# A change to a kernel

A Trainium2 kernel in raw Bass. Each change is traced through the code before it is run; then its result is given, and at the end why.

## The inputs

From the reference program:

~~~python
D_MODEL = 1024
BATCH = 1
SEQ = 256
DEPTH = 2
D_FF = 2816
D_MIX = D_MODEL
POOL_CH = D_MIX // 2
POOL_WINDOWS = (2, 4, 8, 16)
POOL_GROUPS = len(POOL_WINDOWS)
POOL_GC = POOL_CH // POOL_GROUPS
CONV_CH = D_MIX - POOL_CH
CONV_WIDTH = 31
AB_IN = POOL_CH + 2 * CONV_CH
SGU_CH = D_MIX
SGU_HEADS = 8
SGU_HC = SGU_CH // SGU_HEADS
CHUNK = 128
N_EVEN = (DEPTH + 1) // 2
N_ODD = DEPTH // 2
EPS = 1e-6
kernel_name = "hybrid_pool_conv_sgu_macaron"
_drawn_inputs = setup_inputs
def setup_inputs(seed: int = 0) -> dict:
    key = jax.random.key(seed)
    ks = iter(jax.random.split(key, 32))
    def nrm(shape, scale):
        return jax.random.normal(next(ks), shape, jnp.float32) * scale
    def gain(shape):
        return 1.0 + nrm(shape, 0.05)
    return {
        "x": nrm((BATCH, SEQ, D_MODEL), 1.0),
        "ffn1_norm": gain((DEPTH, D_MODEL)),
        "ffn1_w_in": nrm((DEPTH, D_MODEL, 2 * D_FF), D_MODEL ** -0.5),
        "ffn1_w_out": nrm((DEPTH, D_FF, D_MODEL), D_FF ** -0.5),
        "mix_norm": gain((DEPTH, D_MODEL)),
        "ffn2_norm": gain((DEPTH, D_MODEL)),
        "ffn2_w_in": nrm((DEPTH, D_MODEL, 2 * D_FF), D_MODEL ** -0.5),
        "ffn2_w_out": nrm((DEPTH, D_FF, D_MODEL), D_FF ** -0.5),
        "ab_w_in": nrm((N_EVEN, D_MODEL, AB_IN), D_MODEL ** -0.5),
        "pool_w": nrm((N_EVEN, POOL_GROUPS, POOL_GC, POOL_GC), POOL_GC ** -0.5),
        "pool_b": nrm((N_EVEN, POOL_GROUPS, POOL_GC), 0.02),
        "pool_scale": 0.5 + nrm((N_EVEN, POOL_CH), 0.05),
        "conv_w": nrm((N_EVEN, CONV_WIDTH, CONV_CH), CONV_WIDTH ** -0.5),
        "conv_b": nrm((N_EVEN, CONV_CH), 0.02),
        "conv_ln_g": gain((N_EVEN, CONV_CH)),
        "conv_ln_b": nrm((N_EVEN, CONV_CH), 0.02),
        "ab_w_out": nrm((N_EVEN, D_MIX, D_MODEL), D_MIX ** -0.5),
        "sgu_w_in": nrm((N_ODD, D_MODEL, 2 * SGU_CH), D_MODEL ** -0.5),
        "sgu_ln_g": gain((N_ODD, SGU_CH)),
        "sgu_ln_b": nrm((N_ODD, SGU_CH), 0.02),
        "sgu_w": nrm((N_ODD, SGU_HEADS, CHUNK, CHUNK), CHUNK ** -0.5),
        "sgu_b": 1.0 + nrm((N_ODD, SGU_HEADS, CHUNK), 0.05),
        "sgu_w_out": nrm((N_ODD, SGU_CH, D_MODEL), SGU_CH ** -0.5),
        "final_norm": gain((D_MODEL,)),
    }
def setup_inputs(seed=0):
    import zlib
    import numpy as np
    out = dict(_drawn_inputs(seed))
    spreads = {}
    factors = {'pool_b': 7.805,
     'conv_b': 3.172,
     'conv_ln_b': 6.462,
     'sgu_ln_g': 3.727,
     'sgu_ln_b': 8.0,
     'sgu_b': 3.485}
    for name, (base, spread) in spreads.items():
        noise = np.random.default_rng([zlib.crc32(name.encode()), seed]).standard_normal(out[name].shape)
        drawn = base * np.exp(spread * noise) if base else spread * noise
        out[name] = __import__('jax').numpy.asarray(drawn.astype(out[name].dtype))
    for name, factor in factors.items():
        out[name] = (out[name] * factor).astype(out[name].dtype)
    return out
~~~

## The kernel

This version passes the check below. Parts that the changes do not touch are left out, as marked.

~~~python
from contextlib import ExitStack
import concourse.bass as bass
from concourse import mybir
ALU = mybir.AluOpType
ACT = mybir.ActivationFunctionType
F32 = mybir.dt.float32
F32R = mybir.dt.float32r
I32 = mybir.dt.int32
# ... lines 9 to 15 stand in the diff
RAW = 3
RING = 6
def at(count, per, i):
    return count if i is None else i * per + count
def hybrid_trunk(nc, x, ffn1_norm, ffn1_w_in, ffn1_w_out, mix_norm, ffn2_norm, ffn2_w_in, ffn2_w_out,
                 ab_w_in, pool_w, pool_b, pool_scale, conv_w, conv_b, conv_ln_g, conv_ln_b, ab_w_out,
                 sgu_w_in, sgu_ln_g, sgu_ln_b, sgu_w, sgu_b, sgu_w_out, final_norm, out):
    _, T, D = x.shape
    TT = T // P
    KD = D // P
    FF = ffn1_w_out.shape[1]
# ... lines 27 to 29 left out
    TAPS = conv_w.shape[1]
    CT = CONV_CH // P
    G = len(POOL_WINDOWS)
    HEADS = sgu_w.shape[1]
    HALF = D // 2
# ... lines 35 to 37 left out
    stages = [("ffn", ffn1_w_in[0], ffn1_w_out[0], ffn1_norm[0]), ("mix0", None, None, mix_norm[0]),
              ("ffn", ffn2_w_in[0], ffn2_w_out[0], ffn2_norm[0]),
              ("ffn", ffn1_w_in[1], ffn1_w_out[1], ffn1_norm[1]), ("mix1", None, None, mix_norm[1]),
              ("ffn", ffn2_w_in[1], ffn2_w_out[1], ffn2_norm[1])]
    gains = [s[3] for s in stages] + [final_norm]
# ... lines 43 to 46 left out
    base, fill0, ffn0, unit0, gated0 = [0], [0], [0], [0], [0]
    for kind, *_ in stages:
        base.append(base[-1] + slabs_of[kind])
        fill0.append(fill0[-1] + banks_of[kind])
        ffn0.append(ffn0[-1] + (STEPS if kind == "ffn" else 0))
        unit0.append(unit0[-1] + units_of[kind])
        gated0.append(gated0[-1] + gated_of[kind])
# ... lines 54 to 60 stand in the diff
            order += ["taps", "columns"]
        if kind == "mix0":
            order += [("pooled", 0), ("pooled", 1), ("pool", 0), ("pool", 1), "var", "spread"]
        if kind == "mix1":
            order += [("spatial_w", 0), ("spatial_w", 1)] + [("spatial", j) for j in range(4)]
    small = {name: n for n, name in enumerate(order)}
    with ExitStack() as ctx:
        def sb(name, shape, dt=F32):
            return ctx.enter_context(nc.sbuf_tensor(name, shape, dt))
        def sem(name):
            return ctx.enter_context(nc.semaphore(name))
        raw = sb("raw", [P, RAW, SLAB])
        w_hi = sb("w_hi", [P, RING, SLAB], F32R)
        w_lo = sb("w_lo", [P, RING, SLAB], F32R)
        xres = sb("xres", [P, TT, D])
        xs = sb("xs", [P, TT, D])
        xn_hi = sb("xn_hi", [P, KD, T], F32R)
        xn_lo = sb("xn_lo", [P, KD, T], F32R)
        act_hi = sb("act_hi", [P, KD, T], F32R)
        act_lo = sb("act_lo", [P, KD, T], F32R)
        sgh = sb("sgh", [P, 2, 2, T])
        gain = sb("gain", [P, 2, D])
        scratch = sb("scratch", [P, 6144])
# ... lines 84 to 89 stand in the diff
        minus_half = sb("minus_half", [P, TT])
        cnt_i = sb("cnt_i", [P, 16], I32)
        share = sb("share", [P, G, 16])
        pool_bias = sb("pool_bias", [P, G])
        warm = sb("warm", [P, 1])
# ... lines 95 to 99 left out
        CONSTS = 11
        ga = ctx.enter_context(nc.psum_tensor("ga", [P, 2, T], F32))
        ub = ctx.enter_context(nc.psum_tensor("ub", [P, 2, T], F32))
        row = [b[:, :, :].rearrange("p a b -> p (a b)") for b in (ga, ub)]
        acc = [[ctx.enter_context(nc.psum_tensor(f"acc{t}{h}", [P, HALF], F32)) for h in range(2)]
               for t in range(TT)]
        tp = [ctx.enter_context(nc.psum_tensor(f"tp{b}", [P, 512], F32)) for b in range(2)]
# ... lines 107 to 122 left out
        y = xs[:, 0, :].rearrange("p (c t) -> p c t", c=CT)
        yc = xs[:, 1, :].rearrange("p (c t) -> p c t", c=CT)
        sq = sgh[:, :, :, :].rearrange("p a b t -> p (a b) t")
# ... lines 126 to 131 stand in the diff
        uT = scratch[:, 0:KD * T].rearrange("p (k t) -> p k t", k=KD)
        ln_g = scratch[:, 2048:2048 + D]
        ln_b = scratch[:, 3072:3072 + D]
# ... lines 135 to 148 stand in the diff
        first_out = sem("first_out")
        first_rows = sem("first_rows")
        gated = sem("gated")
        hidden_full = sem("hidden_full")
        ga_free = sem("ga_free")
        ub_free = sem("ub_free")
        h_hi_done = sem("h_hi_done")
        h_done = sem("h_done")
        consts = sem("consts")
# ... lines 158 to 160 left out
        x_ready = sem("x_ready")
        ms_ready = sem("ms_ready")
        eps_ready = sem("eps_ready")
        rstd_ready = sem("rstd_ready")
        xs_ready = sem("xs_ready")
        small_full = sem("small_full")
        small_free = sem("small_free")
        xn_hi_ready = sem("xn_hi_ready")
# ... lines 169 to 189 left out
        scaled = [sem(f"scaled{h}") for h in range(2)]
# ... lines 191 to 193 left out
        def _(sp):
            def load(n, dst, src, i=None):
                if n >= RAW or i is not None:
                    sp.wait_ge(lo_split, at(n - RAW + 1, RING, i))
                for a in range(2):
                    sp.dma_start(dst(raw[:, n % RAW, :])[a], src[a]).then_inc(raw_landed[n % RAW], 16)
# ... lines 200 to 203 left out
            def load_in(n, w, o, i=None):
                src = in_view(w)[:, :, o:o + WIDTH]
                load(n, lambda slab: whole(slab, WIDTH), (src[:, 0:KD // 2], src[:, KD // 2:]), i)
            def load_out(n, w, c, i=None):
                src = out_view(w)[:, c, :]
                load(n, lambda slab: whole(slab, D), (src[:, 0:1], src[:, 1:2]), i)
            def load_rows(n, w, half, o, i=None):
                src = in_view(w)[:, 4 * half:4 * half + 4]
                def columns(slab):
                    both = slab.rearrange("p (c n) -> p c n", n=WIDE)
# ... lines 214 to 221 stand in the diff
                    .then_inc(gain_landed[k % 2], 16)
            def in_view(w):
                return w.rearrange("(c p) n -> p c n", p=P)
            def out_view(w):
                return w.rearrange("(c p) n -> p c n", p=P)
            def pair(o, other, i=None):
# ... lines 228 to 244 stand in the diff
                            for a in range(2):
                                load_rows(n + a, w_in, a, pair(s * WIDTH, FF, i), run)
                            load_out(n + 2, w_out, bass.ds(i * 4 + 2 * (s - 1), 2), run)
                    turn(0, None)
                    if k == 0:
                        sp.dma_start(pw, pool_w[0].rearrange("g c d -> c g d")).then_inc(mix0_landed, 16)
                        sp.dma_start(tap_rows, conv_w[0]).then_inc(mix0_landed, 16)
# ... lines 252 to 255 left out
                        for r, src in enumerate(rows):
                            sp.dma_start(col_rows[r * CT:(r + 1) * CT, :], src).then_inc(mix0_landed, 16)
# ... lines 258 to 286 left out
                else:
# ... lines 288 to 292 left out
                    sp.wait_ge(slab_used, b)
# ... lines 294 to 298 left out
            for t in range(TT):
                for h in range(2):
                    sp.wait_ge(scaled[h], t + 1)
                    sp.dma_start(out[0, t * P:(t + 1) * P, h * HALF:(h + 1) * HALF],
                                 xs[:, t, h * HALF:(h + 1) * HALF]).then_inc(out_landed, 16)
# ... lines 304 to 320 stand in the diff
                for lo, hi in ((0, 2), (2, 3)):
                    part = window[:, :, lo:hi, :].rearrange("p g b t -> p g (b t)")
                    pool.affine_select(out=part, in_=part, compare_op=ALU.is_ge, fill=0.0, base=0,
                                       pattern=[[0, G], [1, (hi - lo) * P]], channel_multiplier=-1)\
# ... lines 325 to 341 left out
            def root(lo, hi):
# ... lines 343 to 345 left out
                pool.tensor_tensor(rstd[:, lo:hi], ms_eps[:, lo:hi], minus_half[:, lo:hi], ALU.pow)\
                    .then_inc(rstd_ready, 1)
            for k in range(len(stages) + 1):
# ... lines 349 to 352 left out
                kind = stages[k][0] if k < len(stages) else None
                if kind == "mix0":
                    root(0, TT)
                if kind == "mix1":
                    pool.wait_ge(spatial_landed, 16)
                    pool.affine_select(out=spatial_w, in_=spatial_w, compare_op=ALU.is_ge, fill=0.0, base=0,
                                       pattern=[[0, HEADS], [-1, P]], channel_multiplier=1)\
                        .then_inc(mask_ready, 1)
                    root(0, TT)
# ... lines 362 to 376 stand in the diff
                    split(nxt)
# ... lines 378 to 398 stand in the diff
                    act.wait_ge(x_ready, 4 * (last - 1) + 2 * t + h + 1)
                    c, o = slice(h * HALF, (h + 1) * HALF), (2 * t + h) * HALF
                    act.activation(scratch[:, o:o + HALF], xres[:, t, c], ACT.Square, scale=float(D) ** -0.5,
                                   accum_out=ms[:, t, h:h + 1]).then_inc(ms_ready, 1)
                act.wait_ge(gained, 2 * t + 2)
                act.wait_ge(rstd_ready, ROOTS - 1 + t)
                act.activation(xs[:, t, HALF:], xs[:, t, HALF:], ACT.Copy, scale=rstd[:, t:t + 1])\
                    .then_inc(scaled[1], 1)
            def gate(n, f, func, i=None, per=2):
                act.wait_ge(slab_used, at(n + 1, RING, i))
# ... lines 409 to 445 stand in the diff
                    n = b + 2 + 3 * (STEPS - 3)
# ... lines 447 to 454 stand in the diff
                        n += 2
                elif kind == "mix0":
                    gate_rows(0, b, r, f, ACT.Sigmoid)
# ... lines 458 to 460 left out
                    act.wait_ge(small_full, n + 1)
                    act.wait_ge(consts, CONSTS)
                    act.activation(conv_in[:, 0:2, LEAD:], tp[n % 2][:, :].rearrange("p (j t) -> p j t", j=2),
                                   ACT.Copy).then_inc(small_free, 1)
# ... lines 465 to 525 left out
                else:
# ... lines 527 to 537 left out
                    for j in range(4):
                        bank, free = ((ga, ga_free), (ub, ub_free))[j % 2]
                        act.wait_ge(slab_used, b + 5 + j)
                        act.activation(uT[:, 2 * j:2 * j + 2, :], bank[:, :, :], ACT.Gelu).then_inc(free, 1)
# ... lines 542 to 551 left out
        def _(dve):
            nxt = 0
            steps = 0
# ... lines 555 to 568 stand in the diff
                while nxt <= min(n, TOTAL - 1):
                    split(nxt)
                    nxt += 1
# ... lines 572 to 576 left out
            def root_wait(value):
                nonlocal roots
                roots += 1
# ... lines 580 to 599 stand in the diff
                                             in1=gain[:, k % 2, c], op0=ALU.mult, op1=ALU.mult)\
# ... lines 601 to 607 stand in the diff
                                      hi.bitcast(F32), ALU.subtract).then_inc(small_free, 1)
            def final(t):
                last = len(stages)
                if t == 0:
                    dve.wait_ge(first_out, last)
                for h in range(2):
                    if t == 1:
                        if h == 0:
                            dve.wait_ge(half_out, 1)
                        else:
                            dve.wait_ge(slab_used, base[last])
# ... lines 619 to 625 stand in the diff
                    dve.tensor_tensor(xs[:, t, c], xres[:, t, c], gain[:, last % 2, c], ALU.mult)\
                        .then_inc(gained, 1)
                dve.wait_ge(ms_ready, 4 * last + 2 * t + 2)
                root_wait(dve.tensor_scalar(ms_eps[:, t:t + 1], ms[:, t, 0:1], ms[:, t, 1:2], EPS,
                                            ALU.add, ALU.add))
# ... lines 631 to 646 stand in the diff
                                  tp[bank][:, :].rearrange("p (j t) -> p j t", j=2),
# ... lines 648 to 654 stand in the diff
                dve.wait_ge(share_done, G)
                dve.reciprocal(share[:, :, :], share[:, :, :]).then_inc(share_done, 1)
                dve.wait_ge(share_done, G + 1)
# ... lines 658 to 672 stand in the diff
                    with dve.Fori(0, (STEPS - 3) // 2) as i:
                        for j in range(2):
# ... lines 675 to 682 stand in the diff
                    if k == 0:
                        n = small["taps"]
                        dve.wait_ge(small_full, n + 1)
                        dve.tensor_copy(taps[:, :, :],
                                        tp[n % 2][:, 0:CT * TAPS].rearrange("p (c k) -> p c k", c=CT))\
                            .then_inc(small_free, 1)
                        n = small["columns"]
                        dve.wait_ge(small_full, n + 1)
                        dve.tensor_copy(cols[:, :, :], tp[n % 2][:, 0:5 * CT].rearrange("p (r c) -> p r c", c=CT))\
                            .then_inc(small_free, 1)
                        dve.wait_ge(small_free, n + 1)
                        dve.tensor_tensor(pool_bias[:, :], cols[:, 0, :], cols[:, 1, :], ALU.mult)\
                            .then_inc(cols_ready, 1)
                    n = b + 2 + 3 * (STEPS - 3)
# ... lines 697 to 704 stand in the diff
                        n += 2
                elif kind == "mix0":
                    product_rows(0, g, e)
# ... lines 708 to 711 left out
                    last = {}
# ... lines 713 to 824 left out
        def _(pe):
            def three(dst, s_hi, s_lo, m_hi, m_lo, start, stop):
                pe.matmul(dst, s_hi, m_hi, start=start, stop=False)
                pe.matmul(dst, s_hi, m_lo, start=False, stop=False)
                return pe.matmul(dst, s_lo, m_hi, start=False, stop=stop)
            def slab_ready(n, i=None):
                pe.wait_ge(lo_split, at(n + 1, RING, i))
            def slab_in(n, bank, between=None):
                for j in range(2):
                    if between is not None and j == 1:
                        between()
                    for c in range(KD):
                        o = c * WIDTH + j * P
                        mm = three(bank[:, j, :], w_hi[:, n % RING, o:o + P], w_lo[:, n % RING, o:o + P],
                                   xn_hi[:, c, :], xn_lo[:, c, :], c == 0, c == KD - 1)
                return mm
            def rows_in(n, t, half, fresh=None, between=None):
                tok = slice(t * P, (t + 1) * P)
# ... lines 843 to 850 stand in the diff
                    mm = three(row[t], xn_hi[:, c, tok], xn_lo[:, c, tok], w_hi[:, n % RING, o],
                               w_lo[:, n % RING, o], c == 0, c == KD - 1)
                return mm
            def slab_out(n, t, tile, start, stop, between=None, half=None, parts=(0, 1)):
                tok = slice(t * P, (t + 1) * P)
                for c in parts:
                    if between is not None and c == 1:
                        between()
                    for h in range(2):
                        o = slice(c * D + h * HALF, c * D + (h + 1) * HALF)
                        mm = three(acc[t][h][:, :], act_hi[:, tile + c, tok], act_lo[:, tile + c, tok],
                                   w_hi[:, n % RING, o], w_lo[:, n % RING, o], start and c == 0, stop and c == 1)
                        if half is not None and (c, h) == (1, 0):
                            mm.then_inc(half, 1)
                return mm
            def small_bank(name):
                n = small[name]
                if n >= 2:
                    pe.wait_ge(small_free, n - 1)
                return tp[n % 2]
# ... lines 871 to 904 stand in the diff
                    between()
                slab_ready(n + 1, i)
                rows_in(n + 1, 0, 1).then_inc(first_rows, 1)
                rows_in(n + 1, 1, 1).then_inc(slab_used, 1)
            def turned(bank):
                for j in range(2):
                    for t in range(TT):
                        o = j * T + t * P
                        mm = pe.transpose(bank[:, o:o + P], sgh[:, 1, t, j * P:(j + 1) * P], ident[:, :])
                mm.then_inc(hidden_full, 1)
            def hidden(k, f):
                bank = small_bank(("hidden", k))
                pe.wait_ge(ub_free, f + 1)
# ... lines 918 to 929 left out
            def tail(k, slabs, ready, start=None):
                for t in range(TT):
                    for a, (n, tile) in enumerate(slabs):
# ... lines 933 to 937 left out
                        if last and t == TT - 1:
                            if k + 1 < len(stages):
                                between = lambda: transposes(k + 1, 0)
                            else:
                                half = half_out
                        mm = slab_out(n, t, tile, start == n, last, between, half)
                        if t == TT - 1:
                            mm.then_inc(slab_used, 1)
                    if t == 0:
                        mm.then_inc(first_out, 1)
# ... lines 948 to 962 stand in the diff
                        for t in range(TT):
                            mm = slab_out(n, t, 2 * slot, start, False)
                        mm.then_inc(slab_used, 1)
# ... lines 966 to 1124 left out
~~~

## The check

Each version is built for the chip and then run in the instruction-level simulator with its race detector on. The run must end, and the outputs must be finite and agree with the reference within bounds. A version can fail by a data race, a semaphore race, a deadlock, NaN or inf, wrong values, a read of memory that it has not written, or a refusal by the build. The simulator fills memory that was never written with NaN and refuses most reads of bytes that still belong to an earlier tile.

## Change 1, to the kernel above

~~~diff
--- before.py
+++ after.py
@@ -9,7 +9,7 @@
 P = 128
 EPS = 1e-6
 POOL_WINDOWS = (2, 4, 8, 16)
-WARM_UP = 14
+WARM_UP = 4
 SLAB = 2048
 WIDTH = 256
 WIDE = 512
@@ -54,7 +54,7 @@
     TOTAL = base[-1]
     order = []
     for k, (kind, *_) in enumerate(stages):
-        order += [("norm", k, t, h) for t in range(TT) for h in range(2)]
+        order += [("norm", k, t, h) for t in range(TT) for h in ((0, 1) if k else (1,))]
         if kind == "mix0":
             order += [("hidden", k)]
         if k == 0:
@@ -84,6 +84,7 @@
         ident = sb("ident", [P, P])
         ones = sb("ones", [P, P])
         avg = sb("avg", [P, P])
+        gain_cols = sb("gain_cols", [P, KD])
         ms = sb("ms", [P, TT, 2])
         ms_eps = sb("ms_eps", [P, TT])
         rstd = sb("rstd", [P, TT])
@@ -126,6 +127,9 @@
         SHARED = 10
         pe_taps = [(CT - 1, q) for q in range(TAPS)] + [(CT - 2, q) for q in range(TAPS - SHARED, TAPS)]
         DIAGS = 2 * D // P
+        gain_rows = xs[0:KD, 1, HALF:HALF + P]
+        def gain_count(k):
+            return 16 * (k // 2 + k % 2)
         def tap_diag(m):
             half, o = m % DIAGS // KD, m % KD * P
             return (xs if half == 0 else gain)[:, 1, o:o + P]
@@ -135,14 +139,21 @@
         sb_rep = scratch[:, 4096:4096 + HEADS * P].rearrange("p (h s) -> p h s", h=HEADS)
         spatial_wT = scratch[:, 5120:5120 + HEADS * P].rearrange("p (h s) -> p h s", h=HEADS)
         spatial_w = sgh[:, :, :, :].rearrange("p a b t -> p (a b t)").rearrange("p (h s) -> p h s", h=HEADS)
-        x_landed = [sem(f"x_landed{t}") for t in range(TT)]
+        x_landed = [[sem(f"x_landed{t}{h}") for h in range(2)] for t in range(TT)]
+        rows_landed = sem("rows_landed")
+        gain_turned = sem("gain_turned")
+        gain_cols_ready = sem("gain_cols_ready")
+        early_landed = [sem(f"early_landed{n}") for n in range(2)]
         gain_landed = [sem(f"gain_landed{i}") for i in range(2)]
         mix0_landed = sem("mix0_landed")
         mix1_landed = sem("mix1_landed")
         spatial_landed = sem("spatial_landed")
         raw_landed = [sem(f"raw_landed{i}") for i in range(RAW)]
-        hi_half = sem("hi_half")
-        lo_half = sem("lo_half")
+        hi_piece = sem("hi_piece")
+        lo_piece = sem("lo_piece")
+        pair_full = sem("pair_full")
+        first_hi = sem("first_hi")
+        first_lo = sem("first_lo")
         hi_split = sem("hi_split")
         lo_split = sem("lo_split")
         slab_used = sem("slab_used")
@@ -214,8 +225,8 @@
                     return both[:, :, 0:WIDTH], both[:, :, WIDTH:]
                 load(n, columns, [src[:, :, c] for c in o], i)
             def gain_load(k):
-                if k >= 2:
-                    sp.wait_ge(xs_ready, 4 * (k - 1))
+                if k >= 3:
+                    sp.wait_ge(xs_ready, 4 * (k - 2))
                 if k == 3:
                     sp.wait_ge(slab_used, base[2])
                 sp.dma_start(gain[:, k % 2, :], gains[k].rearrange("(a d) -> a d", a=1).broadcast_to([P, D]))\
@@ -228,17 +239,29 @@
                 if i is None:
                     return slice(o, o + WIDTH), slice(o + other, o + other + WIDTH)
                 return bass.ds(i * (2 * WIDTH) + o, WIDTH), bass.ds(i * (2 * WIDTH) + (o + other), WIDTH)
-            sp.dma_start(xres[:, 0, :], x[0, 0:P, :]).then_inc(x_landed[0], 16)
+            def load_x(t, h):
+                c = slice(h * HALF, (h + 1) * HALF)
+                sp.dma_start(xres[:, t, c], x[0, t * P:(t + 1) * P, c]).then_inc(x_landed[t][h], 16)
+            def load_quarters(n, w, half, o):
+                src = in_view(w)[:, 4 * half:4 * half + 4]
+                slab = raw[:, n, :].rearrange("p (c n) -> p c n", n=WIDE)
+                for a, landed in ((0, early_landed[n]), (2, raw_landed[n])):
+                    for j, c in enumerate(o):
+                        sp.dma_start(slab[:, a:a + 2, j * WIDTH:(j + 1) * WIDTH], src[:, a:a + 2, c])\
+                            .then_inc(landed, 16)
             for k, (kind, w_in, w_out, _) in enumerate(stages):
                 b = base[k]
                 if kind == "ffn":
                     if k == 0:
-                        gain_load(0)
-                    load_rows(b, w_in, 0, pair(0, FF))
-                    if k == 0:
-                        for t in range(1, TT):
-                            sp.dma_start(xres[:, t, :], x[0, t * P:(t + 1) * P, :]).then_inc(x_landed[t], 16)
-                    load_rows(b + 1, w_in, 1, pair(0, FF))
+                        load_x(0, 0)
+                        load_quarters(0, w_in, 0, pair(0, FF))
+                        load_x(1, 0)
+                        load_x(0, 1)
+                        load_x(1, 1)
+                        load_quarters(1, w_in, 1, pair(0, FF))
+                    else:
+                        load_rows(b, w_in, 0, pair(0, FF))
+                        load_rows(b + 1, w_in, 1, pair(0, FF))
                     def turn(i, run):
                         for j in range(2):
                             n, s = b + 2 + 3 * j, 1 + j
@@ -304,17 +327,17 @@
             sp.wait_ge(out_landed, 16 * 2 * TT)
         @block.gpsimd
         def _(pool):
-            pool.memset(minus_half[:, :], -0.5).then_inc(consts, 1)
-            pool.memset(ident[:, :], 0.0).then_inc(consts, 1)
             pool.memset(ones[:, :], 1.0).then_inc(consts, 1)
             pool.memset(avg[:, :], 1.0 / CONV_CH).then_inc(consts, 1)
+            pool.memset(ident[:, :], 0.0).then_inc(consts, 1)
+            pool.memset(minus_half[:, :], -0.5).then_inc(consts, 1)
+            pool.wait_ge(consts, 4)
+            pool.affine_select(out=ident[:, :], in_=ident[:, :], compare_op=ALU.not_equal, fill=1.0,
+                               base=0, pattern=[[-1, P]], channel_multiplier=1).then_inc(consts, 1)
             for g, w in enumerate(POOL_WINDOWS):
                 pool.memset(window[:, g, :, :], 1.0 / w).then_inc(consts, 1)
             pool.memset(conv_in[:, :, 0:LEAD], 0.0).then_inc(consts, 1)
             pool.iota(cnt_i[:, :], pattern=[[1, 16]], base=1, channel_multiplier=0).then_inc(consts, 1)
-            pool.wait_ge(consts, CONSTS - 1)
-            pool.affine_select(out=ident[:, :], in_=ident[:, :], compare_op=ALU.not_equal, fill=1.0,
-                               base=0, pattern=[[-1, P]], channel_multiplier=1).then_inc(consts, 1)
             def windows():
                 pool.wait_ge(share_done, G + 2)
                 n = 0
@@ -362,15 +385,14 @@
         @block.scalar
         def _(act):
             nxt = 0
+            act.dma_start(gain_rows, gains[0].rearrange("(c p) -> c p", p=P)).then_inc(rows_landed, 16)
+            act.wait_ge(consts, 4)
+            act.activation(warm[:, :], minus_half[:, 0:1], ACT.Silu)
             def split(n, i=None):
                 act.wait_ge(raw_landed[n % RAW], at(32 * (n // RAW + 1), 32 * RING // RAW, i))
                 if n >= RING:
                     act.wait_ge(slab_used, at(n - RING + 1, RING, i))
-                o = 0
-                if n == 0:
-                    o = SLAB // 2
-                    act.activation(w_hi[:, 0, 0:o], raw[:, 0, 0:o], ACT.Copy).then_inc(hi_half, 1)
-                act.activation(w_hi[:, n % RING, o:], raw[:, n % RAW, o:], ACT.Copy).then_inc(hi_split, 1)
+                act.activation(w_hi[:, n % RING, :], raw[:, n % RAW, :], ACT.Copy).then_inc(hi_split, 1)
             def split_to(n):
                 nonlocal nxt
                 while nxt <= min(n, TOTAL - 1):
@@ -378,21 +400,62 @@
                     nxt += 1
             def norm(k, t):
                 for h in range(2):
-                    if k == 0:
-                        act.wait_ge(x_landed[t], 16)
-                    else:
-                        act.wait_ge(x_ready, 4 * (k - 1) + 2 * t + h + 1)
+                    act.wait_ge(x_ready, 4 * (k - 1) + 2 * t + h + 1)
                     act.activation(xs[:, t, h * HALF:(h + 1) * HALF], xres[:, t, h * HALF:(h + 1) * HALF],
                                    ACT.Square, scale=float(D) ** -0.5,
                                    accum_out=ms[:, t, h:h + 1]).then_inc(ms_ready, 1)
-                if k == 0 and t == 1:
-                    split_to(1)
                 for h in range(2):
                     n = small[("norm", k, t, h)]
                     act.wait_ge(small_full, n + 1)
                     act.activation(xn_hi[:, 4 * h:4 * h + 4, t * P:(t + 1) * P],
                                    tp[n % 2][:, :].rearrange("p (c t) -> p c t", c=4), ACT.Copy)\
                         .then_inc(xn_hi_ready, 1)
+            def piece(n, lo, hi, landed):
+                act.wait_ge(landed, 32)
+                act.activation(w_hi[:, n, lo:hi], raw[:, n, lo:hi], ACT.Copy)\
+                    .then_inc(hi_split if hi == SLAB else hi_piece, 1)
+            def square(t, h):
+                act.wait_ge(x_landed[t][h], 16)
+                c = slice(h * HALF, (h + 1) * HALF)
+                act.activation(xs[:, t, c], xres[:, t, c], ACT.Square, scale=float(D) ** -0.5,
+                               accum_out=ms[:, t, h:h + 1]).then_inc(ms_ready, 1)
+            def chunk_hi(c, t, bank, a):
+                return act.activation(xn_hi[:, c, t * P:(t + 1) * P], bank[:, a * P:(a + 1) * P], ACT.Copy,
+                                      scale=gain_cols[:, c:c + 1])
+            def pair_hi(t, p):
+                act.wait_ge(pair_full, 2 * t + p + 1)
+                chunk_hi(2 * p, t, acc[t][p], 0)
+                chunk_hi(2 * p + 1, t, acc[t][p], 1).then_inc(first_hi, 1)
+            def second_hi(t):
+                n = small[("norm", 0, t, 1)]
+                act.wait_ge(small_full, n + 1)
+                for a in range(3):
+                    chunk_hi(4 + a, t, tp[n % 2], a)
+                chunk_hi(7, t, tp[n % 2], 3).then_inc(first_hi, 1)
+            def opening():
+                nonlocal nxt
+                square(0, 0)
+                act.wait_ge(gain_cols_ready, 1)
+                pair_hi(0, 0)
+                piece(0, 0, 512, early_landed[0])
+                pair_hi(0, 1)
+                piece(0, 512, 1024, early_landed[0])
+                piece(0, 1024, 1536, raw_landed[0])
+                piece(0, 1536, 2048, raw_landed[0])
+                square(1, 0)
+                pair_hi(1, 0)
+                pair_hi(1, 1)
+                piece(1, 0, 1024, early_landed[1])
+                second_hi(0)
+                piece(1, 1024, 2048, raw_landed[1])
+                second_hi(1)
+                square(0, 1)
+                piece(2, 0, 1024, raw_landed[2])
+                gate_rows(0, 0, 0, 0, ACT.Silu, scaled=True)
+                piece(2, 1024, 2048, raw_landed[2])
+                square(1, 1)
+                gate_rows(1, 0, 0, 0, ACT.Silu, scaled=True)
+                nxt = 3
             def final(t):
                 last = len(stages)
                 for h in range(2):
@@ -409,37 +472,48 @@
                 if f:
                     act.wait_ge(ub_free, at(f, per, i))
                 act.activation(sgh[:, 0, :, :], ga[:, :, :], func).then_inc(ga_free, 1)
-            def gate_rows(t, n, r, f, func, i=None, per=2):
+            def gate_rows(t, n, r, f, func, i=None, per=2, scaled=False):
                 if t == 0:
                     act.wait_ge(first_rows, at(r + 1, per, i))
                 else:
                     act.wait_ge(slab_used, at(n + 2, RING, i))
                 if f:
                     act.wait_ge((ga_free, ub_free)[t], at(f, per, i))
-                act.activation(sgh[:, 0, t, :], row[t][:, 0:WIDTH], func).then_inc(gated, 1)
+                if scaled:
+                    if n == 0:
+                        act.wait_ge(rstd_ready, t + 1)
+                    act.activation(sgh[:, 0, t, :], row[t][:, 0:WIDTH], func, scale=rstd[:, t:t + 1])\
+                        .then_inc(gated, 1)
+                else:
+                    act.activation(sgh[:, 0, t, :], row[t][:, 0:WIDTH], func).then_inc(gated, 1)
             def hidden_hi(slot, bank, e, i=None):
                 act.wait_ge(hidden_full, at(e + 1, 2, i))
                 act.activation(act_hi[:, 2 * slot:2 * slot + 2, :], tp[bank][:, :].rearrange("p (j t) -> p j t", j=2),
                                ACT.Copy).then_inc(h_hi_done, 1)
             for k, (kind, *_) in enumerate(stages):
                 b, f = base[k], fill0[k]
-                norm(k, 0)
-                split_to(b)
-                norm(k, 1)
-                split_to(b + (2 if k == 0 else 1 if kind == "ffn" else 3))
+                if k == 0:
+                    opening()
+                else:
+                    norm(k, 0)
+                    split_to(b)
+                    norm(k, 1)
+                    split_to(b + (1 if kind == "ffn" else 3))
                 r, e = unit0[k], ffn0[k]
                 if kind == "ffn":
-                    gate_rows(0, b, r, f, ACT.Silu)
-                    split_to(b + 3)
-                    gate_rows(1, b, r, f, ACT.Silu)
+                    late = k == 0
+                    if k:
+                        gate_rows(0, b, r, f, ACT.Silu)
+                        split_to(b + 3)
+                        gate_rows(1, b, r, f, ACT.Silu)
                     split_to(b + 5)
                     with act.Fori(0, (STEPS - 3) // 2) as i:
                         for j in range(2):
                             n, s = b + 2 + 3 * j, 1 + j
                             hidden_hi(j, j, e + j, i)
                             split(n + 4, i)
-                            gate_rows(0, n, r + s, f + s, ACT.Silu, i)
-                            gate_rows(1, n, r + s, f + s, ACT.Silu, i)
+                            gate_rows(0, n, r + s, f + s, ACT.Silu, i, scaled=late)
+                            gate_rows(1, n, r + s, f + s, ACT.Silu, i, scaled=late)
                             split(n + 5, i)
                             split(n + 6, i)
                     nxt += 3 * (STEPS - 3)
@@ -447,8 +521,8 @@
                     for s in (STEPS - 2, STEPS - 1):
                         hidden_hi((s - 1) % 2, (s - 1) % 2, e + s - 1)
                         split_to(n + 5)
-                        gate_rows(0, n, r + s, f + s, ACT.Silu)
-                        gate_rows(1, n, r + s, f + s, ACT.Silu)
+                        gate_rows(0, n, r + s, f + s, ACT.Silu, scaled=late)
+                        gate_rows(1, n, r + s, f + s, ACT.Silu, scaled=late)
                         if s == STEPS - 1:
                             hidden_hi(2, 0, e + s)
                         split_to(n + 7)
@@ -555,14 +629,8 @@
             roots = 0
             tsplit = []
             def split(n, i=None):
-                o = 0
-                if n == 0:
-                    o = SLAB // 2
-                    dve.wait_ge(hi_half, 1)
-                    dve.tensor_tensor(w_lo[:, 0, 0:o], raw[:, 0, 0:o], w_hi[:, 0, 0:o].bitcast(F32),
-                                      ALU.subtract).then_inc(lo_half, 1)
                 dve.wait_ge(hi_split, at(n + 1, RING, i))
-                dve.tensor_tensor(w_lo[:, n % RING, o:], raw[:, n % RAW, o:], w_hi[:, n % RING, o:].bitcast(F32),
+                dve.tensor_tensor(w_lo[:, n % RING, :], raw[:, n % RAW, :], w_hi[:, n % RING, :].bitcast(F32),
                                   ALU.subtract).then_inc(lo_split, 1)
             def split_to(n):
                 nonlocal nxt
@@ -580,20 +648,19 @@
                 value.then_inc(eps_ready, 1)
                 dve.wait_ge(rstd_ready, roots)
             def norm(k, t):
-                if k:
-                    scale = 0.5 if stages[k - 1][0] == "ffn" else 1.0
-                    if t == 0:
-                        dve.wait_ge(first_out, k)
-                    else:
-                        dve.wait_ge(slab_used, base[k])
-                    for h in range(2):
-                        xh = xres[:, t, h * HALF:(h + 1) * HALF]
-                        dve.scalar_tensor_tensor(out=xh, in0=acc[t][h][:, :], scalar=scale, in1=xh,
-                                                 op0=ALU.mult, op1=ALU.add).then_inc(x_ready, 1)
+                scale = 0.5 if stages[k - 1][0] == "ffn" else 1.0
+                if t == 0:
+                    dve.wait_ge(first_out, k)
+                else:
+                    dve.wait_ge(slab_used, base[k])
+                for h in range(2):
+                    xh = xres[:, t, h * HALF:(h + 1) * HALF]
+                    dve.scalar_tensor_tensor(out=xh, in0=acc[t][h][:, :], scalar=scale, in1=xh,
+                                             op0=ALU.mult, op1=ALU.add).then_inc(x_ready, 1)
                 dve.wait_ge(ms_ready, 4 * k + 2 * t + 2)
                 root_wait(dve.tensor_scalar(ms_eps[:, t:t + 1], ms[:, t, 0:1], ms[:, t, 1:2], EPS,
                                             ALU.add, ALU.add))
-                dve.wait_ge(gain_landed[k % 2], 16 * (k // 2 + 1))
+                dve.wait_ge(gain_landed[k % 2], gain_count(k))
                 for h in range(2):
                     c = slice(h * HALF, (h + 1) * HALF)
                     dve.scalar_tensor_tensor(out=xs[:, t, c], in0=xres[:, t, c], scalar=rstd[:, t:t + 1],
@@ -601,7 +668,7 @@
                         .then_inc(xs_ready, 1)
                 for h in range(2):
                     n = small[("norm", k, t, h)]
-                    dve.wait_ge(xn_hi_ready, 4 * k + 2 * t + h + 1)
+                    dve.wait_ge(xn_hi_ready, 4 * (k - 1) + 2 * t + h + 1)
                     hi = xn_hi[:, 4 * h:4 * h + 4, t * P:(t + 1) * P]
                     dve.tensor_tensor(xn_lo[:, 4 * h:4 * h + 4, t * P:(t + 1) * P],
                                       tp[n % 2][:, :].rearrange("p (c t) -> p c t", c=4),
@@ -619,7 +686,7 @@
                     xh = xres[:, t, h * HALF:(h + 1) * HALF]
                     dve.scalar_tensor_tensor(out=xh, in0=acc[t][h][:, :], scalar=0.5, in1=xh,
                                              op0=ALU.mult, op1=ALU.add).then_inc(x_ready, 1)
-                dve.wait_ge(gain_landed[last % 2], 16 * (last // 2 + 1))
+                dve.wait_ge(gain_landed[last % 2], gain_count(last))
                 for h in range(2):
                     dve.wait_ge(x_ready, 4 * (last - 1) + 2 * t + h + 1)
                     c = slice(h * HALF, (h + 1) * HALF)
@@ -631,16 +698,75 @@
                 dve.wait_ge(gained, 2 * t + 1)
                 dve.tensor_scalar(xs[:, t, 0:HALF], xs[:, t, 0:HALF], rstd[:, t:t + 1], None, ALU.mult)\
                     .then_inc(scaled[0], 1)
+            def piece(n, lo, hi, count):
+                if hi == SLAB:
+                    dve.wait_ge(hi_split, count)
+                else:
+                    dve.wait_ge(hi_piece, count)
+                dve.tensor_tensor(w_lo[:, n, lo:hi], raw[:, n, lo:hi], w_hi[:, n, lo:hi].bitcast(F32),
+                                  ALU.subtract).then_inc(lo_split if hi == SLAB else lo_piece, 1)
+            def chunk_lo(c, t, bank, a):
+                tok = slice(t * P, (t + 1) * P)
+                return dve.scalar_tensor_tensor(out=xn_lo[:, c, tok], in0=bank[:, a * P:(a + 1) * P],
+                                                scalar=gain_cols[:, c:c + 1], in1=xn_hi[:, c, tok].bitcast(F32),
+                                                op0=ALU.mult, op1=ALU.subtract)
+            def pair_lo(t, p):
+                dve.wait_ge(first_hi, 2 * t + p + 1)
+                chunk_lo(2 * p, t, acc[t][p], 0)
+                chunk_lo(2 * p + 1, t, acc[t][p], 1).then_inc(first_lo, 1)
+            def second_lo(t):
+                n = small[("norm", 0, t, 1)]
+                dve.wait_ge(first_hi, 5 + t)
+                for a in range(3):
+                    chunk_lo(4 + a, t, tp[n % 2], a)
+                chunk_lo(7, t, tp[n % 2], 3).then_inc(small_free, 1)
+            def mean_eps(t, squares):
+                nonlocal roots
+                roots += 1
+                dve.wait_ge(ms_ready, squares)
+                dve.tensor_scalar(ms_eps[:, t:t + 1], ms[:, t, 0:1], ms[:, t, 1:2], EPS, ALU.add, ALU.add)\
+                    .then_inc(eps_ready, 1)
+            def opening():
+                nonlocal nxt
+                dve.wait_ge(gain_turned, 1)
+                dve.tensor_copy(gain_cols[:, :], row[1][:, 0:KD]).then_inc(gain_cols_ready, 1)
+                dve.wait_ge(gain_cols_ready, 1)
+                pair_lo(0, 0)
+                piece(0, 0, 512, 1)
+                pair_lo(0, 1)
+                piece(0, 512, 1024, 2)
+                piece(0, 1024, 1536, 3)
+                piece(0, 1536, 2048, 1)
+                pair_lo(1, 0)
+                pair_lo(1, 1)
+                piece(1, 0, 1024, 4)
+                second_lo(0)
+                piece(1, 1024, 2048, 2)
+                second_lo(1)
+                mean_eps(0, 3)
+                piece(2, 0, 1024, 5)
+                product_rows(0, 0, scaled=True)
+                piece(2, 1024, 2048, 3)
+                mean_eps(1, 4)
+                product_rows(1, 0, scaled=True)
+                nxt = 3
             def product(n, f, out):
                 dve.wait_ge(slab_used, n + 1)
                 dve.wait_ge(ga_free, f + 1)
                 dve.tensor_tensor(out, ub[:, :, :], sgh[:, 0, :, :], ALU.mult).then_inc(ub_free, 1)
-            def product_rows(t, g, e=0, i=None):
+            def product_rows(t, g, e=0, i=None, scaled=False):
                 if e and t == 0:
                     dve.wait_ge(hidden_full, at(e, 2, i))
                 dve.wait_ge(gated, at(g + t + 1, 4, i))
-                dve.tensor_tensor(sgh[:, 1, t, :], row[t][:, WIDTH:WIDE], sgh[:, 0, t, :], ALU.mult)\
-                    .then_inc((ga_free, ub_free)[t], 1)
+                if scaled:
+                    if g == 0:
+                        dve.wait_ge(rstd_ready, t + 1)
+                    dve.scalar_tensor_tensor(out=sgh[:, 1, t, :], in0=row[t][:, WIDTH:WIDE],
+                                             scalar=rstd[:, t:t + 1], in1=sgh[:, 0, t, :], op0=ALU.mult,
+                                             op1=ALU.mult).then_inc((ga_free, ub_free)[t], 1)
+                else:
+                    dve.tensor_tensor(sgh[:, 1, t, :], row[t][:, WIDTH:WIDE], sgh[:, 0, t, :], ALU.mult)\
+                        .then_inc((ga_free, ub_free)[t], 1)
             def hidden_lo(slot, bank, e, i=None):
                 dve.wait_ge(h_hi_done, at(e + 1, 2, i))
                 dve.tensor_tensor(act_lo[:, 2 * slot:2 * slot + 2, :],
@@ -648,7 +774,7 @@
                                   act_hi[:, 2 * slot:2 * slot + 2, :].bitcast(F32), ALU.subtract)\
                     .then_inc(h_done, 1)
             def shares():
-                dve.wait_ge(consts, CONSTS - 1)
+                dve.wait_ge(consts, CONSTS)
                 for g, w in enumerate(POOL_WINDOWS):
                     dve.tensor_scalar(share[:, g, :], cnt_i[:, :], float(w), None, ALU.min)\
                         .then_inc(share_done, 1)
@@ -658,15 +784,20 @@
                 dve.tensor_copy(window[:, :, 0, 0:16], share[:, :, :]).then_inc(share_done, 1)
             for k, (kind, *_) in enumerate(stages):
                 b, f, e = base[k], fill0[k], ffn0[k]
-                norm(k, 0)
-                split_to(b)
-                norm(k, 1)
-                split_to(b + (2 if k == 0 else 1 if kind == "ffn" else 3))
+                if k == 0:
+                    opening()
+                else:
+                    norm(k, 0)
+                    split_to(b)
+                    norm(k, 1)
+                    split_to(b + (1 if kind == "ffn" else 3))
                 g = gated0[k]
                 if kind == "ffn":
-                    product_rows(0, g, e)
-                    split_to(b + 3)
-                    product_rows(1, g)
+                    late = k == 0
+                    if k:
+                        product_rows(0, g, e)
+                        split_to(b + 3)
+                        product_rows(1, g)
                     split_to(b + 5)
                     if k == 0:
                         shares()
@@ -675,8 +806,8 @@
                             n, s = b + 2 + 3 * j, 1 + j
                             hidden_lo(j, j, e + j, i)
                             split(n + 4, i)
-                            product_rows(0, g + 2 * s, e + s, i)
-                            product_rows(1, g + 2 * s, e + s, i)
+                            product_rows(0, g + 2 * s, e + s, i, late)
+                            product_rows(1, g + 2 * s, e + s, i, late)
                             split(n + 5, i)
                             split(n + 6, i)
                     nxt += 3 * (STEPS - 3)
@@ -697,8 +828,8 @@
                     for s in (STEPS - 2, STEPS - 1):
                         hidden_lo((s - 1) % 2, (s - 1) % 2, e + s - 1)
                         split_to(n + 5)
-                        product_rows(0, g + 2 * s, e + s)
-                        product_rows(1, g + 2 * s)
+                        product_rows(0, g + 2 * s, e + s, scaled=late)
+                        product_rows(1, g + 2 * s, scaled=late)
                         if s == STEPS - 1:
                             hidden_lo(2, 0, e + s)
                         split_to(n + 7)
@@ -843,8 +974,6 @@
                 if fresh is not None:
                     pe.wait_ge(small_free, fresh + half + 1)
                 for a in range(4):
-                    if n == 0 and t == 0 and a == 2:
-                        slab_ready(0)
                     if between is not None and a in between:
                         between[a]()
                     c, o = 4 * half + a, slice(a * WIDE, (a + 1) * WIDE)
@@ -871,34 +1000,66 @@
             def transposes(k, t, halves=(0, 1)):
                 for h in halves:
                     bank = small_bank(("norm", k, t, h))
-                    pe.wait_ge(xs_ready, 4 * k + 2 * t + h + 1)
+                    if k:
+                        pe.wait_ge(xs_ready, 4 * (k - 1) + 2 * t + h + 1)
+                    else:
+                        pe.wait_ge(x_landed[t][h], 16)
                     for c in range(4):
                         o = h * HALF + c * P
-                        mm = pe.transpose(bank[:, c * P:(c + 1) * P], xs[:, t, o:o + P], ident[:, :])
+                        mm = pe.transpose(bank[:, c * P:(c + 1) * P], (xs if k else xres)[:, t, o:o + P],
+                                          ident[:, :])
                     mm.then_inc(small_full, 1)
             def first_unit(k, f):
                 b = base[k]
                 fresh = [small[("norm", k, t, 0)] for t in range(TT)]
                 late = {2: lambda: transposes(k, 1, (0,)), 3: lambda: transposes(k, 1, (1,))}
-                if f:
-                    pe.wait_ge(ga_free, f)
-                if b:
-                    slab_ready(b)
+                pe.wait_ge(ga_free, f)
+                slab_ready(b)
+                rows_in(b, 0, 0, fresh[0])
+                slab_ready(b + 1)
+                rows_in(b + 1, 0, 1, fresh[0], late).then_inc(first_rows, 1)
+                pe.wait_ge(ub_free, f)
+                rows_in(b, 1, 0, fresh[1]).then_inc(slab_used, 1)
+                rows_in(b + 1, 1, 1, fresh[1]).then_inc(slab_used, 1)
+            def chunk_rows(n, t, half, between):
+                tok = slice(t * P, (t + 1) * P)
+                for a in range(4):
+                    if a in between:
+                        between[a]()
+                    if half == 0:
+                        pe.wait_ge(first_lo, 2 * t + a // 2 + 1)
+                    else:
+                        pe.wait_ge(small_free, small[("norm", 0, t, half)] + 1)
+                    if t == 0 and n == 0 and a < 3:
+                        pe.wait_ge(lo_piece, a + 1)
+                    elif t == 0 and n == 1 and a == 0:
+                        pe.wait_ge(lo_piece, 4)
+                    elif t == 0 and a >= 2:
+                        slab_ready(n)
+                    c, o = 4 * half + a, slice(a * WIDE, (a + 1) * WIDE)
+                    mm = three(row[t], xn_hi[:, c, tok], xn_lo[:, c, tok], w_hi[:, n, o], w_lo[:, n, o],
+                               c == 0, c == KD - 1)
+                return mm
+            def first_pairs(t):
+                pe.wait_ge(x_landed[t][0], 16)
+                for p in range(2):
+                    for a in range(2):
+                        o = (2 * p + a) * P
+                        mm = pe.transpose(acc[t][p][:, a * P:(a + 1) * P], xres[:, t, o:o + P], ident[:, :])
+                    mm.then_inc(pair_full, 1)
+            def opening_unit():
+                chunk_rows(0, 0, 0, {2: lambda: first_pairs(1)})
+                chunk_rows(0, 1, 0, {2: lambda: transposes(0, 0, (1,)), 3: lambda: transposes(0, 1, (1,))})\
+                    .then_inc(slab_used, 1)
+                chunk_rows(1, 0, 1, {}).then_inc(first_rows, 1)
+                chunk_rows(1, 1, 1, {}).then_inc(slab_used, 1)
+            def unit(n, f, i=None, between=None):
+                if n == 2 and i is None:
+                    pe.wait_ge(lo_piece, 5)
                 else:
-                    pe.wait_ge(lo_half, 1)
-                rows_in(b, 0, 0, fresh[0], late if k == 0 else None)
-                if k == 0:
-                    rows_in(b, 1, 0, fresh[1]).then_inc(slab_used, 1)
-                slab_ready(b + 1)
-                rows_in(b + 1, 0, 1, fresh[0], None if k == 0 else late).then_inc(first_rows, 1)
-                if k:
-                    pe.wait_ge(ub_free, f)
-                    rows_in(b, 1, 0, fresh[1]).then_inc(slab_used, 1)
-                rows_in(b + 1, 1, 1, fresh[1]).then_inc(slab_used, 1)
-            def unit(n, f, i=None, between=None):
-                slab_ready(n, i)
+                    slab_ready(n, i)
                 pe.wait_ge(ga_free, at(f, 2, i))
-                rows_in(n, 0, 0)
+                rows_in(n, 0, 0, between={2: lambda: slab_ready(2)} if n == 2 and i is None else None)
                 pe.wait_ge(ub_free, at(f, 2, i))
                 rows_in(n, 1, 0).then_inc(slab_used, 1)
                 if between is not None:
@@ -948,15 +1109,21 @@
             def warm_up(count):
                 for _ in range(count):
                     pe.matmul(ga[:, 0, 0:P], ones[:, :], avg[:, :], start=True, stop=True)
-            pe.wait_ge(consts, 4)
-            warm_up(WARM_UP)
-            pe.wait_ge(consts, CONSTS)
-            transposes(0, 0)
+            pe.wait_ge(consts, 2)
+            warm_up(3)
+            pe.wait_ge(consts, 5)
+            pe.wait_ge(rows_landed, 16)
+            pe.transpose(row[1][:, 0:KD], gain_rows, ident[0:KD, 0:KD]).then_inc(gain_turned, 1)
+            warm_up(1)
+            first_pairs(0)
             warm_up(WARM_UP)
             for k, (kind, *_) in enumerate(stages):
                 b, f, e = base[k], fill0[k], ffn0[k]
                 if kind == "ffn":
-                    first_unit(k, f)
+                    if k == 0:
+                        opening_unit()
+                    else:
+                        first_unit(k, f)
                     def step_out(n, slot, done, start, i=None):
                         slab_ready(n, i)
                         pe.wait_ge(h_done, at(done, 2, i))
~~~

### Trace

**Step 1. The hunks in order.**
- `WARM_UP` goes from 14 to 4.
- The `order` list loses `("norm",0,t,0)`, so `small` numbers from `("norm",0,1,1)` on shift by two.
- `gain_cols` [128, 8] is new. `gain_rows` aliases `xs[0:8,1,512:640]`. `gain_count` is new.
- Semaphores: `x_landed[t][h]`, `rows_landed`, `gain_turned`, `gain_cols_ready`, `early_landed`, `hi_piece`, `lo_piece`, `pair_full`, `first_hi` and `first_lo`. The two half semaphores go.
- SP: `gain_load` counts, x in halves, slabs 0 and 1 in quarters, no load of gain 0.
- Pool: constants reordered, with `ident` finished at count 5.
- ACT: a DMA of the gain rows, a `warm` Silu, `opening()`, `scaled` gates.
- DVE: `opening()`, `mean_eps`, scaled products, counts shifted by one stage.
- PE: `chunk_rows`, `first_pairs`, `opening_unit`, a split wait in `unit`, a new preamble.

**Step 2. Arithmetic.** Is postponing rstd valid? The new operand is x times gain, and row[t] has tokens on partitions, so `rstd[:, t:t+1]` scales token t*128+p. The gate becomes Silu(rstd·g). The product takes `row*rstd*sgh`. Every stage-0 step passes `late` on both engines: the opening, the Fori and the two tail steps. ACT's `scale * in` and DVE's `in0 * gain_cols` form the same product before the low part is taken. In the transposed tile partition p of chunk c is channel c*128+p, and `gain_rows` is "(c p) -> c p" transposed, so `gain_cols[p,c]` is the matching gain.

**Step 3. Constants.** Pool issues ones, avg, ident, minus_half (1 to 4), waits for 4, then the select makes 5. Four windows, conv_in and iota reach 11, equal to `CONSTS = 11`. PE waits for 2 before ones and avg, and for 5 before ident. ACT reads minus_half after 4. Pool's own read of minus_half follows its wait for 4. The removed wait for CONSTS-1 also covered window: `windows()` waits for share_done G+2, which follows DVE's `wait_ge(consts, CONSTS)`. The order survives.

**Step 4. Gain columns.** The ACT DMA writes xs, and PE waits `rows_landed, 16`. The transpose takes [8,128] with an 8x8 identity into row[1][:,0:8]. DVE copies after gain_turned and waits on its own gain_cols_ready before using the scalar; a semaphore is one of the cures that the Trainium skill's VectorE page gives for a stale same-engine scalar operand. Can square(1,1) overwrite the rows while PE reads? ACT already waited gain_cols_ready, which follows gain_turned. Can chunk_rows(0,1) overwrite row[1] under the copy? It waits first_lo 3, issued by DVE after that copy completed.

**Step 5. Slab pieces.** Quarter loads: early_landed[n] takes two DMAs (32) for chunks 0 and 1, columns 0 to 1023; raw_landed[n] takes two (32) for the rest. Slab 3 later waits raw_landed[0] at 64, which is consistent. ACT's hi_piece values are 1, 2, 3 (slab 0), 4 (slab 1), 5 (slab 2), and hi_split 1, 2, 3 at the ends. DVE waits 1, 2, 3, then hi_split 1, then 4, hi_split 2, 5, hi_split 3. PE on slab 0 waits lo_piece 1, 2, 3 and, for a=3, lo_split 1. On slab 1, a=0 waits lo_piece 4, a=1 lies in that same piece, and a=2 waits lo_split 2. In `unit(2)`, lo_piece 5 covers a=0 and 1, and `slab_ready(2)` stands before a=2. SP's load 3 waits lo_split 1, after all four DVE pieces of raw 0.

**Step 6. x chunks and PSUM.** PE's first_pairs(0) writes acc[0][0] and acc[0][1], raising pair_full to 1 and 2; t=1 gives 3 and 4. ACT waits 2t+p+1 and raises first_hi; DVE waits that and raises first_lo. Could ACT and DVE read one bank at once? DVE starts on acc[t][p] only after ACT's second chunk of that bank, and ACT then moves elsewhere. In tp, first_hi 5 and 6 separate second_hi from second_lo, and small_free 1 and 2 gate the half-1 chunks. The first output matmul into acc follows PE's waits for first_lo up to 4. Row[0]'s accumulation spans other starts, but those fall in other banks, and the skill's PSUM page confines the clear to one bank.

**Step 7. Is there a cycle?** PE a=0 and a=1 of t=0 need first_lo 1 and lo_piece 2. ACT and DVE provide those before needing pair_full 3. PE then does first_pairs(1) before a=2, so ACT's pair_hi(1,0) can proceed after its slab-0 pieces. chunk_rows(0,1) needs first_lo 3, then transposes both second halves, then needs first_lo 4; ACT's second_hi(0) waits small_full 1 only after pair_hi(1,1). gate_rows(0) needs rstd_ready 1: DVE runs mean_eps(0,3) after second_lo(1), and the third square, (0,1), is issued by ACT before piece(2) and that gate. mean_eps(1,4) comes after product_rows(0), while ACT's square(1,1) precedes gate_rows(1). Pool's order in lines 349 to 352 is not printed. Both eps values are still produced before `shares()`, as before. No cycle appears.

**Step 8. rstd and ms lifetime.** Stage 0 now reads rstd to its last step. Stage 1's root follows DVE's `wait_ge(first_out, 1)`, and that needs both products of step STEPS-1, which DVE issued after waiting for gated. ACT's reads are therefore finished. Squares give ms_ready 4, so norm(1,0)'s wait for 6 still fits, and `roots` is 2 either way.

**Step 9. Shifted counts.** Norms 0 and 1, taps 2, columns 3: taps waits small_full 3, columns waits small_free 4, and norm 1 begins at 4. Parity of every later tp bank is unchanged. xs_ready and xn_hi_ready both use 4*(k-1). gain_load(3) waits 4, the end of stage 1's norm, and gain 2 finds slot 0 unused in printed code. gain_count gives 16, 16, 32, 32, 48, 48 for k=1 to 6. Slots 1, 0, 1, 0, 1, 0 receive exactly those loads. Unprinted users of xs_ready, xn_hi_ready or gain slot 0 cannot be checked.

**Step 10. Legality and space.** Each added DVE scalar_tensor_tensor has one PSUM input, one SBUF tensor and an SBUF [P,1] scalar, all from partition 0. ACT Copy with a pointer scale already appears in `final`. The `scaled` parameter shadows the semaphore list only inside functions that do not use the list. SBUF: raw 24576, w_hi and w_lo 98304, xres and xs 16384, xn and act 32768, sgh 4096, gain 8192 and scratch 24576 give 208896 bytes. Three [P,P] tiles add 1536, and the small printed ones roughly 350. Lines 95 to 99 are unseen, so the total stays open against about 208 KiB, but the growth is 32 bytes.

**Step 11. Weighing.** No fault is found in the printed lines. The riskiest new access is the reuse of xs and row[1] for the gain columns. It is closed by ACT's `act.wait_ge(gain_cols_ready, 1)` and by PE's first_lo wait. Remaining doubt lies in unprinted waits with shifted counts and in the space total. The forecast is a pass.

Verdict before the run: it passes the check (chance of passing: 80 in 100).

### Result

The version passed the check.

## Why change 1 passed

A near version failed with a data race:

~~~text
PsumBankConflict: PSUM bank conflict (core 0): DVE READ(tp0) and the earlier Activation READ(tp0) both use PSUM bank 6, partitions 0-31, and nothing orders them: the earlier instruction is Activation instruction #8 and engine DVE is only synchronized with Activation instructions through #4.
Prior Instruction I-795 : ACT Activation out=[dt.float32r@xn_hi_set+768:[[2048, 128], [1, 128]]] in=[dt.float32@tp0_set+384:[[512, 128], [1, 128]], 0, dt.float32@gain_cols_set+3:[[8, 128], [1, 1]], 0] func=ActivationFunctionType.Copy  update:S[first_hi]++1
[cut]
~~~

From that version to this one (the hunks that bear on the fault; 7 others are left out):

~~~diff
--- before.py
+++ after.py
@@ -422,27 +420,34 @@
                 act.activation(xs[:, t, c], xres[:, t, c], ACT.Square, scale=float(D) ** -0.5,
                                accum_out=ms[:, t, h:h + 1]).then_inc(ms_ready, 1)
-            def chunk_hi(t, h, lo=0, hi=4):
-                n = small[("norm", 0, t, h)]
+            def chunk_hi(c, t, bank, a):
+                return act.activation(xn_hi[:, c, t * P:(t + 1) * P], bank[:, a * P:(a + 1) * P], ACT.Copy,
+                                      scale=gain_cols[:, c:c + 1])
+            def pair_hi(t, p):
+                act.wait_ge(pair_full, 2 * t + p + 1)
+                chunk_hi(2 * p, t, acc[t][p], 0)
+                chunk_hi(2 * p + 1, t, acc[t][p], 1).then_inc(first_hi, 1)
+            def second_hi(t):
+                n = small[("norm", 0, t, 1)]
                 act.wait_ge(small_full, n + 1)
-                for a in range(lo, hi):
-                    c = 4 * h + a
-                    act.activation(xn_hi[:, c, t * P:(t + 1) * P], tp[n % 2][:, a * P:(a + 1) * P], ACT.Copy,
-                                   scale=gain_cols[:, c:c + 1]).then_inc(first_hi, 1)
+                for a in range(3):
+                    chunk_hi(4 + a, t, tp[n % 2], a)
+                chunk_hi(7, t, tp[n % 2], 3).then_inc(first_hi, 1)
             def opening():
                 nonlocal nxt
                 square(0, 0)
                 act.wait_ge(gain_cols_ready, 1)
-                chunk_hi(0, 0, 0, 2)
+                pair_hi(0, 0)
                 piece(0, 0, 512, early_landed[0])
-                chunk_hi(0, 0, 2, 4)
+                pair_hi(0, 1)
                 piece(0, 512, 1024, early_landed[0])
                 piece(0, 1024, 1536, raw_landed[0])
                 piece(0, 1536, 2048, raw_landed[0])
                 square(1, 0)
-                chunk_hi(1, 0)
+                pair_hi(1, 0)
+                pair_hi(1, 1)
                 piece(1, 0, 1024, early_landed[1])
-                chunk_hi(0, 1)
+                second_hi(0)
                 piece(1, 1024, 2048, raw_landed[1])
-                chunk_hi(1, 1)
+                second_hi(1)
                 square(0, 1)
                 piece(2, 0, 1024, raw_landed[2])
@@ -701,14 +706,19 @@
                 dve.tensor_tensor(w_lo[:, n, lo:hi], raw[:, n, lo:hi], w_hi[:, n, lo:hi].bitcast(F32),
                                   ALU.subtract).then_inc(lo_split if hi == SLAB else lo_piece, 1)
-            def chunk_lo(t, h, lo=0, hi=4):
-                n = small[("norm", 0, t, h)]
-                for a in range(lo, hi):
-                    c = 4 * h + a
-                    dve.wait_ge(first_hi, chunks(t, h) + a + 1)
-                    dve.scalar_tensor_tensor(out=xn_lo[:, c, t * P:(t + 1) * P], in0=tp[n % 2][:, a * P:(a + 1) * P],
-                                             scalar=gain_cols[:, c:c + 1],
-                                             in1=xn_hi[:, c, t * P:(t + 1) * P].bitcast(F32),
-                                             op0=ALU.mult, op1=ALU.subtract)\
-                        .then_inc(small_free if a == 3 else first_lo, 1)
+            def chunk_lo(c, t, bank, a):
+                tok = slice(t * P, (t + 1) * P)
+                return dve.scalar_tensor_tensor(out=xn_lo[:, c, tok], in0=bank[:, a * P:(a + 1) * P],
+                                                scalar=gain_cols[:, c:c + 1], in1=xn_hi[:, c, tok].bitcast(F32),
+                                                op0=ALU.mult, op1=ALU.subtract)
+            def pair_lo(t, p):
+                dve.wait_ge(first_hi, 2 * t + p + 1)
+                chunk_lo(2 * p, t, acc[t][p], 0)
+                chunk_lo(2 * p + 1, t, acc[t][p], 1).then_inc(first_lo, 1)
+            def second_lo(t):
+                n = small[("norm", 0, t, 1)]
+                dve.wait_ge(first_hi, 5 + t)
+                for a in range(3):
+                    chunk_lo(4 + a, t, tp[n % 2], a)
+                chunk_lo(7, t, tp[n % 2], 3).then_inc(small_free, 1)
             def mean_eps(t, squares):
                 nonlocal roots
~~~

The opening could most easily break where ACT and DVE read the same PSUM bank in turn. The PSUM page counts ScalarE read with VectorE read on one bank and quadrant as a collision, so disjoint columns do not help.

In the passing version `pair_hi` puts the increment only on its second chunk, `chunk_hi(2 * p + 1, t, acc[t][p], 1).then_inc(first_hi, 1)`, and `pair_lo` starts with `dve.wait_ge(first_hi, 2 * t + p + 1)`. ACT is then done with `acc[t][p]` before DVE reads it. `second_hi` and `second_lo` do the same for a `tp` bank: four pairs, then counts 5 and 6.

The near version put `.then_inc(first_hi, 1)` on every chunk, and DVE waited per chunk with `chunks(t, h) + a + 1`. DVE could read one chunk of `tp0` while ACT was still reading another. The message names ACT instruction #8, reading `tp0_set+384` with `gain_cols_set+3`. That is chunk 3 of token tile 0, while DVE was ordered only through #4. The DVE instruction is not printed; it is likely a `chunk_lo` of the same tile.

By the PSUM page, such reads that overlap in time raise an error on a chip and mostly return wrong data; the near version was not run on one.

The trace in hindsight. Step 6 decided it: "DVE starts on acc[t][p] only after ACT's second chunk of that bank", with first_hi 5 and 6 for tp. The near run shows this as the real risk, although step 11 ranks the xs and `row[1]` reuse first.

False steps. Step 2 counts the opening among the steps that pass `late`; it passes `scaled=True`, to the same effect. Step 7: "then transposes both second halves, then needs first_lo 4". Only `transposes(0, 0, (1,))` precedes that wait; `transposes(0, 1, (1,))` runs at a = 3, after it. No cycle follows either way. Step 10: "the small printed ones roughly 350"; the printed ones sum to 412 bytes, `gain_cols` included.

The pass settles the open doubts on space, on the shifted counts in unprinted lines, and on Pool's order in step 7.

To carry over. When a change hands chunks of one PSUM bank from ScalarE to VectorE, check that the semaphore reaches the count VectorE waits for only after ScalarE's last read of that bank, since reads of different columns by two engines still collide.
